# Transformer encoder layer with four token mixers and routed experts

A Trainium2 kernel in Tile, and a series of changes to it. Each change is traced through the code, then its result is given.

The kernel normalizes 256 tokens of width 2048, runs attention, convolution, HGRN and retention mixers from split float32r projections, adds the output projection and normalizes again. A router then assigns tokens to 16 experts with 64 slots each. For each pair of experts, one-hot matmuls gather the rows, `gate_up`, `hidden` and `down` compute the experts, and `scatter` adds the weighted result to `accum`. Expert weights stream through the tiles that `wtile` deals out in turn from `ring_0`, `ring_a` and `ring_b`, and the last pair is finished block by block from `loads` before the closing layer norm. Tile supplies the semaphores and the slot waits, while `tc.manual_schedule` keeps named engines in code order for parts of the kernel.

## The inputs

The reference program's inputs, by name, type and shape:

~~~text
x: float32 [1, 256, 2048]
emb_ln_g: float32 [2048]
emb_ln_b: float32 [2048]
w_in: float32 [1, 2048, 6912]
attn_sink: float32 [1, 8]
conv_w: float32 [1, 3, 512]
hgrn_lb: float32 [1, 512]
hgrn_norm_g: float32 [1, 512]
ret_decay_logit: float32 [1, 2, 4]
ret_norm_g: float32 [1, 512]
w_out: float32 [1, 2048, 2048]
ln1_g: float32 [1, 2048]
ln1_b: float32 [1, 2048]
router_w: float32 [2048, 16]
router_b: float32 [16]
w_gate: float32 [1, 16, 2048, 1024]
w_up: float32 [1, 16, 2048, 1024]
w_down: float32 [1, 16, 1024, 2048]
ln2_g: float32 [1, 2048]
ln2_b: float32 [1, 2048]
~~~

## The kernel

This version passes the check below. Parts that the changes do not touch are left out, as marked.

~~~python
import math
from contextlib import ExitStack
import concourse.bass as bass
import concourse.tile as tile
from concourse import mybir
from concourse._compat import with_exitstack
from concourse.masks import make_identity
F32 = mybir.dt.float32
F32R = mybir.dt.float32r
BF16 = mybir.dt.bfloat16
I8 = mybir.dt.int8
AF = mybir.ActivationFunctionType
ALU = mybir.AluOpType
AX = mybir.AxisListType
PSUM = bass.MemoryType.PSUM
P = 128
S = 256
D = 2048
KD = D // P
NT = S // P
HEADS = 4
A_HEADS = 8
NE = 16
NG = 4
EG = 4
FE = 1024
CAP = 64
OVF_AT = 4
N_RING_0 = 3
N_RING_A = 11
N_RING_B = 2
N_RING = N_RING_0 + N_RING_A + N_RING_B
WINDOW = 128
LN_EPS = 1e-5
HN_EPS = 1e-6
ALPHA = 2.0 ** 0.25
_SPLIT = dict(a_q=512, a_k=128, a_v=128, c_b=512, c_c=512, c_h=512, g_q=512, g_zf=512, g_zb=512,
              g_i=512, g_o=512, r_q=512, r_k=512, r_v=512, r_g=512)
COL = {}
_o = 0
for _n, _w in _SPLIT.items():
    COL[_n] = _o
    _o += _w
Y_ATTN, Y_CONV, Y_HGRN, Y_RET = 0, 4, 8, 12
WARM = (12, 12, 3, 3, 22)
AHEAD = (3, 6, 9, 11, 14, 16, 19, 21, 24, 27, 29)
GATHER = {0: ((0, 2), (2, 2)), 2: ((4, 4),), 4: ((8, 4),), 6: ((12, 4),)}
def view(ap, offset, dims):
    return bass.AP(tensor=ap.tensor, offset=ap.offset + offset,
                   ap=[list(ap.ap[0])] + [list(d) for d in dims])
@with_exitstack
def encoder_kernel(ctx, tc, x, emb_ln_g, emb_ln_b, w_in, attn_sink, conv_w, hgrn_lb, hgrn_norm_g,
# ... lines 53 to 55 left out
    V, A, G, T = nc.vector, nc.scalar, nc.gpsimd, nc.tensor
    const = ctx.enter_context(tc.tile_pool(name="const", bufs=1, side="left"))
    stat = ctx.enter_context(tc.tile_pool(name="stat", bufs=4, side="left"))
    acc_pool = ctx.enter_context(tc.tile_pool(name="ps_acc", bufs=4, space=PSUM))
    mix_ps = ctx.enter_context(tc.tile_pool(name="ps_mix", bufs=4, space=PSUM))
    def bank(name):
        return mix_ps.tile([P, 512], F32, name=name, tag="mix")
    def abank(name):
        return acc_pool.tile([P, 512], F32, name=name, tag="acc")
    w_cm = tc.tile_pool(name="wstage", bufs=1, side="left")
    wp = w_cm.__enter__()
    y_cm = tc.tile_pool(name="ypool", bufs=1, side="left")
    yp = y_cm.__enter__()
    ring_0 = ctx.enter_context(tc.tile_pool(name="ring_0", bufs=1, side="right",
                                             reuse_waits="tile"))
    m_cm = tc.tile_pool(name="mixing", bufs=1, side="right")
    mp = m_cm.__enter__()
    order = tc.manual_schedule(engines={mybir.EngineType.PE, mybir.EngineType.Pool,
                                        mybir.EngineType.SP})
    order.__enter__()
    rings = [(ring_0, N_RING_0)]
    n_ring = [0]
    spare = []
    fetched = []
    def wtile(name):
        if n_ring[0] == N_RING and spare:
            return spare.pop(0)
        i = n_ring[0] % N_RING
        n_ring[0] += 1
        for pool, n in rings:
            if i < n:
                return pool.tile([P, 2048], F32, name=name, tag="w", bufs=n)
            i -= n
    def load_gate_up(e, k0, wi):
        wt = wtile(f"w{wi}_{e}_{k0}").rearrange("p (k f) -> p k f", k=2)
        nc.sync.dma_start(wt, (w_gate, w_up)[wi][0, e, k0 * P:(k0 + 2) * P, :]
                          .rearrange("(k p) f -> p k f", p=P))
        return wt
    def fetch(n):
        for _ in range(n):
            i = len(fetched)
            fetched.append(load_gate_up(0, i // 2 * 2, i % 2))
    x_sb = const.tile([P, NT, D], F32, name="x_sb")
    for t in range(NT):
        for c in range(2):
            nc.sync.dma_start(x_sb[:, t, c * 1024:(c + 1) * 1024],
                              x[0, t * P:(t + 1) * P, c * 1024:(c + 1) * 1024])
    ident = const.tile([P, P], F32, name="ident")
    make_identity(nc, ident)
    half = const.tile([P, 2 * HEADS], F32, name="half")
    G.memset(half[:], -0.5)
    rows_e = mp.tile([32, P], F32, name="rows_e")
    for i, src in enumerate((emb_ln_g, emb_ln_b)):
        A.dma_start(rows_e[16 * i:16 * i + 16, :], src.rearrange("(k p) -> k p", p=P))
    def wdma(src, k0, c0, n, name):
        raw = wp.tile([P, 2, 512], F32, name=f"raw_{name}", tag="raw", bufs=4)
        nc.sync.dma_start(raw[:, :, :n], src[k0 * P:(k0 + 2) * P, c0:c0 + n]
                          .rearrange("(k p) c -> p k c", p=P))
        return raw
    raws = [wdma(w_in[0], k0, COL["g_zf"], 512, f"g_zf{k0}") for k0 in range(0, 8, 2)]
    NROW = 16 * 4 + 12 + 4 * 3
    rows = const.tile([NROW, P], F32, name="rows")
    R_1G, R_1B, R_2G, R_2B, R_CW, R_HG, R_RG, R_LB = 0, 16, 32, 48, 64, 76, 80, 84
    for r0, n, src in ((R_LB, 4, hgrn_lb[0]), (R_1G, 16, ln1_g[0]), (R_1B, 16, ln1_b[0]),
                       (R_2G, 16, ln2_g[0]), (R_2B, 16, ln2_b[0]), (R_HG, 4, hgrn_norm_g[0]),
                       (R_RG, 4, ret_norm_g[0])):
        nc.sync.dma_start(rows[r0:r0 + n, :], src.rearrange("(k p) -> k p", p=P))
    nc.sync.dma_start(rows[R_CW:R_CW + 12, :], conv_w[0].rearrange("w (k p) -> (w k) p", p=P))
    dl_bc = const.tile([P, 8], F32, name="dl_bc")
    nc.sync.dma_start(dl_bc[:], ret_decay_logit.rearrange("o a h -> o (a h)").broadcast_to([P, 8]))
    sink_bc = const.tile([P, A_HEADS], F32, name="sink_bc")
    nc.sync.dma_start(sink_bc[:], attn_sink.broadcast_to([P, A_HEADS]))
    rb_bc = const.tile([P, NE], F32, name="rb_bc")
    nc.sync.dma_start(rb_bc[:], router_b.rearrange("(o e) -> o e", o=1).broadcast_to([P, NE]))
    rw_sb = const.tile([P, KD, NE], F32, name="rw_sb")
    nc.sync.dma_start(rw_sb[:], router_w.rearrange("(k p) e -> p k e", p=P))
    def blk(name):
        return mp.tile([P, 1024], F32, name=name, tag="blk", bufs=10)
    def rstd_of(dst, var, eps):
        n = var.shape[-1]
        G.tensor_scalar(dst, var, float(eps), None, op0=ALU.add)
        G.tensor_tensor(out=dst, in0=dst, in1=half[:, :n], op=ALU.pow)
    def affine(i, dst, src, scale, shift):
        if i % 2:
            A.activation(dst, src, AF.Identity, bias=shift, scale=scale)
        else:
            V.tensor_scalar(dst, src, scale, shift, op0=ALU.mult, op1=ALU.add)
    masks = const.tile([P, 7, P], I8, name="masks")
    slot = const.tile([P, CAP], F32, name="slot")
    tri = const.tile([P, P], BF16, name="tri")
    ones_bf = const.tile([P, P], BF16, name="ones_bf")
    ones = const.tile([P, P], F32, name="ones")
    lower = const.tile([P, 4, 4], I8, name="lower")
    cols = const.tile([P, NROW], F32, name="cols")
    lbs = const.tile([P, 4, 4], F32, name="lbs")
    lg = const.tile([P, 8], F32, name="lg")
    dabs = mp.tile([P, 384], F32, name="dabs")
    rpos = mp.tile([P, 384], F32, name="rpos")
    rneg = mp.tile([P, 384], F32, name="rneg")
    def col(base, k):
        return cols[:, base + k:base + k + 1]
    zmask = mp.tile([P, P], I8, name="zmask")
    def level_masks(levels):
        for i in levels:
            m = 1 << i
            mk = masks[:, i, :].rearrange("p (n m) -> p n m", m=m)
            G.affine_select(out=mk, in_=zmask.rearrange("p (n m) -> p n m", m=m),
                            pattern=[[-m, P // m], [0, m]], compare_op=ALU.is_ge, fill=1.0,
                            base=0, channel_multiplier=1)
            G.affine_select(out=mk, in_=mk, pattern=[[m, P // m], [0, m]], compare_op=ALU.is_ge,
                            fill=1.0, base=m - 1, channel_multiplier=-1)
    def router_masks():
        G.iota(slot[:], pattern=[[1, CAP]], base=1, channel_multiplier=0,
               allow_small_or_imprecise_dtypes=True)
        G.memset(ones_bf[:], 1.0)
        G.affine_select(out=tri[:], in_=ones_bf[:], pattern=[[1, P]], compare_op=ALU.is_gt, fill=0.0,
                        base=0, channel_multiplier=-1)
        G.memset(ones[:], 1.0)
        G.affine_select(out=lower[:], in_=zmask[:, :16].rearrange("p (a b) -> p a b", a=4),
                        pattern=[[-1, 4], [1, 4]], compare_op=ALU.is_ge,
                        fill=1.0, base=0, channel_multiplier=0)
    def distances():
        rel = mp.tile([P, 384], F32, name="rel", tag="dec", bufs=2)
        G.iota(rel[:], pattern=[[1, 384]], base=-P, channel_multiplier=-1,
               allow_small_or_imprecise_dtypes=True)
        far = mp.tile([P, 384], F32, name="far", tag="dec", bufs=2)
        G.tensor_scalar(rpos[:], rel[:], 0.0, None, op0=ALU.max)
        G.tensor_scalar(rneg[:], rel[:], -1.0, 0.0, op0=ALU.mult, op1=ALU.max)
        G.tensor_add(dabs[:], rpos[:], rneg[:])
        G.tensor_scalar(far[:], dabs[:], float(WINDOW), 1e30, op0=ALU.is_gt, op1=ALU.mult)
        G.tensor_add(dabs[:], dabs[:], far[:])
    def keep_warm(n):
        pw = bank("pw")
        for _ in range(n):
            T.matmul(pw[:, :P], ident[:], ident[:], start=True, stop=True)
    start = tc.manual_schedule(engines={mybir.EngineType.DVE, mybir.EngineType.Activation})
    start.__enter__()
    cols_e = mp.tile([P, 32], F32, name="cols_e")
    hT_hi = mp.tile([P, KD, S], F32R, name="hT_hi")
    hT_lo = mp.tile([P, KD, S], F32R, name="hT_lo")
    st_e = stat.tile([P, NT, 4, 6], F32, name="st_e", bufs=1)
    mv_e = stat.tile([P, NT, 2], F32, name="mv_e", bufs=1)
    rs_e = stat.tile([P, NT], F32, name="rs_e", bufs=1)
    nmr_e = stat.tile([P, 1], F32, name="nmr_e", bufs=1)
    h32 = {}
    def x_part(t, c):
        return x_sb[:, t, c * 512:(c + 1) * 512]
    def x_stats(t, cs):
        for c in cs:
            V.bn_stats(out=st_e[:, t, c, :], in_=x_part(t, c))
    def x_mean(t):
        V.bn_aggr(out=mv_e[:, t, :], in_=st_e[:, t].rearrange("p a b -> p (a b)"))
        rstd_of(rs_e[:, t:t + 1], mv_e[:, t, 1:2], LN_EPS)
    def x_norm(t, c):
        sl = x_part(t, c)
        if t == 0:
            A.activation(sl, sl, AF.Identity, bias=nmr_e[:], scale=rs_e[:, 0:1])
        else:
            V.tensor_scalar(sl, sl, mv_e[:, 1, 0:1], rs_e[:, 1:2], op0=ALU.subtract, op1=ALU.mult)
    def x_turn(t, c):
        pt = bank(f"pt_x{t}_{c}")
        for j in range(4):
            k = c * 4 + j
            T.transpose(pt[:, j * P:(j + 1) * P], x_sb[:, t, k * P:(k + 1) * P], ident[:])
        h32[t, c] = pt, blk(f"h32_{t}_{c}")[:, :512].rearrange("p (j t) -> p j t", j=4)
    def x_affine(t, c, js, i):
        pt, h = h32[t, c]
        for j in js:
            k = c * 4 + j
            affine(i, h[:, j, :], pt[:, j * P:(j + 1) * P], cols_e[:, k:k + 1],
                   cols_e[:, 16 + k:17 + k])
    def x_hi(t, c, j0=0, n=4):
        k0 = c * 4 + j0
        A.copy(hT_hi[:, k0:k0 + n, t * P:(t + 1) * P], h32[t, c][1][:, j0:j0 + n, :])
    def x_lo(t, c, j0=0, n=4):
        k0 = c * 4 + j0
        (V if t else G).tensor_tensor(out=hT_lo[:, k0:k0 + n, t * P:(t + 1) * P],
                                      in0=h32[t, c][1][:, j0:j0 + n, :],
                                      in1=hT_hi[:, k0:k0 + n, t * P:(t + 1) * P].bitcast(F32),
                                      op=ALU.subtract)
    def w_hi(raw, n, name):
        his = [wp.tile([P, 512], F32R, name=f"hi_{name}_{kk}", tag="hi", bufs=4) for kk in range(2)]
        for kk in range(2):
            A.copy(his[kk][:, :n], raw[:, kk, :n])
        return his
    def w_lo(raw, his, n, name, kks=(0, 1)):
        los = []
        for kk in kks:
            lo = wp.tile([P, 512], F32R, name=f"lo_{name}_{kk}", tag="lo", bufs=4)
            V.tensor_sub(lo[:, :n], raw[:, kk, :n], his[kk][:, :n].bitcast(F32))
            los.append(lo)
        return los
# ... lines 248 to 267 left out
        def w_split(i):
            raw = raws.pop(0) if raws else wdma(w_in[0], 2 * i, COL["g_zf"], 512, f"g_zf{2 * i}")
            hi = w_hi(raw, 512, f"g_zf{2 * i}")
            return hi, w_lo(raw, hi, 512, f"g_zf{2 * i}")
# ... lines 272 to 324 left out
    def constants():
# ... lines 326 to 336 left out
        lt = mp.tile([P, 3, 8], F32, name="lt")
# ... lines 338 to 354 left out
    def pump():
        while tasks:
            try:
                next(tasks[0])
                return
            except StopIteration:
                tasks.pop(0)
    def drain():
        while tasks:
            pump()
    def wload(src, k0, c0, n, name):
        raw = wdma(src, k0, c0, n, name)
        hi = w_hi(raw, n, name)
        return hi, w_lo(raw, hi, n, name)
    def project(name, ft, tf, chunks=None):
        c0 = COL[name]
        n = ft * P + tf
# ... lines 372 to 393 left out
    y_hi = yp.tile([P, KD, S], F32R, name="y_hi")
    y_lo = yp.tile([P, KD, S], F32R, name="y_lo")
    def split_y(f, src32, n):
        A.copy(y_hi[:, f:f + n, :], src32)
        V.tensor_sub(y_lo[:, f:f + n, :], src32, y_hi[:, f:f + n, :].bitcast(F32))
    def to_y(name, src, f0, gcol):
        y32 = blk(f"y32_{name}").rearrange("p (f s) -> p f s", f=4)
        for fp in range(2):
# ... lines 402 to 415 left out
    def to_tokens(name, acct):
        o = blk(name).rearrange("p (t f) -> p t f", t=NT)
        for t in range(NT):
            A.copy(o[:, t, :], acct[t][:])
        return o
    def silu_gate(name, acct):
        o = blk(f"s_{name}").rearrange("p (t f) -> p t f", t=NT)
        for t in range(NT):
            A.activation(o[:, t, :], acct[t][:], AF.Sigmoid)
            V.tensor_mul(o[:, t, :], o[:, t, :], acct[t][:])
        return o
    QQ = mp.tile([P, 2, HEADS, S], F32, name="QQ", tag="big", bufs=1)
    KK = ring_0.tile([P, 2, HEADS, S], F32, name="KK", tag="w", bufs=N_RING_0)
    TT = []
# ... lines 430 to 453 left out
    def hgrn_levels():
# ... lines 455 to 466 left out
        for lev in range(7):
            m = 1 << lev
            n2 = HEADS * S // (2 * m)
            def part(arr, j, side):
                return view(arr[:, j, 0, :], side * m, [[2 * m, n2], [1, m]])
            def tot(arr, side, n):
                return view(arr[:, 0, :], side * m, [[2 * m, n2], [0, n]])
            km = blk(f"km{m}")
# ... lines 475 to 508 left out
    def hgrn_out(gi, sgo):
        yh = blk("yh").rearrange("p (t f) -> p t f", t=NT)
        for b in range(NT):
# ... lines 512 to 517 left out
            ms = stat.tile([P, HEADS], F32, name=f"ms_h{b}", tag="ms")
            sq = mp.tile([P, 512], F32, name=f"sq_h{b}", tag="tmp", bufs=2)
# ... lines 520 to 542 left out
    def attention(aq, ak, av):
        def scores(g, b):
# ... lines 545 to 559 left out
            mx = stat.tile([P, 4], F32, name=f"mx{b}{g}", tag="mx")
# ... lines 561 to 563 left out
            es = stat.tile([P, 4], F32, name=f"es{b}{g}", tag="es")
# ... lines 565 to 567 left out
            den = stat.tile([P, 4], F32, name=f"den{b}{g}", tag="den")
# ... lines 569 to 576 left out
        def transposed(g, b, sc, pT):
            for hp in range(2):
                pp = bank(f"pp{b}{g}{hp}")
                for hh in range(2):
                    for sb in range(NT):
                        T.transpose(pp[:, (hh * 2 + sb) * P:(hh * 2 + sb + 1) * P],
                                    sc[:, hp * 2 + hh, sb * P:(sb + 1) * P], ident[:])
                V.tensor_copy(pT[hp][:, :, :, b, :], pp.rearrange("p (h s t) -> p h s t", h=2, s=NT))
        def weighted(g, pT):
            po = bank(f"pa{g}")
            for hp in range(2):
                for j in range(2):
                    for sb in range(NT):
                        T.matmul(po[64 * j:64 * j + 64, hp * S:(hp + 1) * S],
                                 av[:, sb, g * 64:(g + 1) * 64],
                                 pT[hp][:, j, sb].rearrange("p b t -> p (b t)"),
                                 start=(sb == 0), stop=(sb == NT - 1))
            split_y(Y_ATTN + 2 * g, po.rearrange("p (f s) -> p f s", f=2), 2)
# ... lines 595 to 625 left out
    def value_rows():
        pt = bank("pt_v")
        for t in range(NT):
            T.transpose(pt[:, t * P:(t + 1) * P], vT[:, t * P:(t + 1) * P], ident[:])
        A.copy(akv[:, 512:768], pt[:, :S])
        yield
    tasks.append(value_rows())
    tasks.append(attention(aq, ak, av))
    for c in range(4):
        for par, op in ((emb_ln_g, ALU.mult), (emb_ln_b, ALU.add)):
            bc = mp.tile([P, 512], F32, name=f"bc{c}{op}", tag="tmp", bufs=2)
# ... lines 637 to 641 left out
    def ret_scores(rq, rk, Aret):
        for h in range(HEADS):
            dec = mp.tile([P, 384], F32, name=f"dec{h}", tag="dec", bufs=2)
# ... lines 645 to 657 left out
    def ret_out(Aret, rv, srg):
        yr = blk("yr").rearrange("p (t f) -> p t f", t=NT)
        for b in range(NT):
            po = bank(f"pr_o{b}")
            for h in range(HEADS):
                o = po[:, h * P:(h + 1) * P]
                for sb in range(NT):
                    T.matmul(o, Aret[:, h, sb, b * P:(b + 1) * P], rv[:, sb, h * P:(h + 1) * P],
                             start=(sb == 0), stop=(sb == NT - 1))
            st = stat.tile([P, HEADS, 6], F32, name=f"st_r{b}", tag="st")
            mv = stat.tile([P, HEADS, 2], F32, name=f"mv_r{b}", tag="mvh")
            for h in range(HEADS):
                V.bn_stats(out=st[:, h, :], in_=po[:, h * P:(h + 1) * P])
                V.bn_aggr(out=mv[:, h, :], in_=st[:, h, :])
            rs = stat.tile([P, HEADS], F32, name=f"rs_r{b}", tag="ms")
            rstd_of(rs[:], mv[:, :, 1], HN_EPS)
            for h in range(HEADS):
                sl = yr[:, b, h * P:(h + 1) * P]
                V.tensor_scalar(sl, po[:, h * P:(h + 1) * P], mv[:, h, 0:1], rs[:, h:h + 1],
                                op0=ALU.subtract, op1=ALU.mult)
            G.tensor_mul(yr[:, b, :], yr[:, b, :], srg[:, b, :])
            yield
        yield
        yield
        yield
        yield
        to_y("r", yr, Y_RET, R_RG)
        yield
# ... lines 686 to 693 left out
    Aret = mp.tile([P, HEADS, NT, S], F32, name="Aret", tag="big", bufs=1)
    tasks.append(ret_scores(rq, rk, Aret))
    _, acct = project("r_v", 0, 512)
    rv = to_tokens("rv", acct)
    _, acct = project("r_g", 0, 512)
    srg = silu_gate("r_g", acct)
    tasks.append(ret_out(Aret, rv, srg))
    fetch(1)
    grw = const.tile([P, KD, 2, NE], F32, name="grw")
    rsum = const.tile([P, 2, NE], F32, name="rsum")
    def router_sums():
        for i, base in ((0, R_1G), (1, R_1B)):
            V.tensor_tensor(out=grw[:, :, i, :], in0=rw_sb[:],
                            in1=cols[:, base:base + KD].rearrange("p (k o) -> p k o", o=1)
                            .to_broadcast([P, KD, NE]), op=ALU.mult)
        ksum = stat.tile([P, 2, NE], F32, name="ksum", tag="ksum", bufs=1)
        V.reduce_sum(ksum[:], grw.rearrange("p k i e -> p i e k"), axis=AX.X)
        yield
        pl = bank("prs")
        T.matmul(pl[:, :2 * NE], ones[:], ksum.rearrange("p i e -> p (i e)"), start=True, stop=True)
        V.tensor_copy(rsum[:, 0, :], pl[:, :NE])
        V.tensor_add(rsum[:, 1, :], pl[:, NE:2 * NE], rb_bc[:])
        yield
    tasks.append(router_sums())
    accs, _ = project("c_c", 4, 0)
    cc = blk("cc").rearrange("p (f s) -> p f s", f=4)
# ... lines 720 to 726 left out
    def convolution():
        for f in range(4):
            w = [col(R_CW, 4 * j + f) for j in range(3)]
            V.tensor_scalar(cv[:, f, 0:1], cc[:, f, 0:1], w[1], None, op0=ALU.mult)
            V.tensor_scalar(cv[:, f, 1:S], cc[:, f, 0:S - 1], w[0], None, op0=ALU.mult)
            V.scalar_tensor_tensor(out=cv[:, f, 1:S], in0=cc[:, f, 1:S], scalar=w[1],
                                   in1=cv[:, f, 1:S], op0=ALU.mult, op1=ALU.add)
            V.scalar_tensor_tensor(out=cv[:, f, 0:S - 1], in0=cc[:, f, 1:S], scalar=w[2],
                                   in1=cv[:, f, 0:S - 1], op0=ALU.mult, op1=ALU.add)
            yield
    tasks.append(convolution())
    accs, _ = project("c_b", 4, 0)
    drain()
    for i in range(2):
        sl = cv[:, 2 * i:2 * i + 2, :].rearrange("p f s -> p (f s)")
        V.tensor_mul(sl, sl, accs[i][:])
        split_y(Y_CONV + 2 * i, cv[:, 2 * i:2 * i + 2, :], 2)
    m_cm.__exit__(None, None, None)
    ring_a = ctx.enter_context(tc.tile_pool(name="ring_a", bufs=1, side="right",
                                             reuse_waits="tile"))
    rings.append((ring_a, N_RING_A))
    pre_cm = tc.tile_pool(name="pre", bufs=1, side="right")
    pre = pre_cm.__enter__()
    st1 = const.tile([P, NT, 4, 6], F32, name="st1")
    rlog = const.tile([P, NT, NE], F32, name="rlog")
    strips = const.tile([P, NE], F32, name="strips")
    V.reduce_sum(strips[:], ident.rearrange("p (j e) -> p e j", j=4)[:, :NE, :], axis=AX.X)
    logT = []
    def router_part(n):
        preT = pre.tile([P, NT, 512], F32, name=f"preT{n}", tag="preT")
# ... lines 757 to 763 left out
        if n == 0:
            logT.append(bank("plogT"))
        for j in range(4):
            T.matmul(logT[0][32 * j:32 * j + 32, :S],
                     grw[:, 4 * n + j].rearrange("p i e -> p (i e)"),
                     preT[:, :, j * P:(j + 1) * P], start=(n == 0), stop=(n == 3))
        yield
    warm = const.tile([P, 1], F32, name="warm")
    A.activation(warm[:], y_hi[:, Y_CONV, 0:1].bitcast(F32), AF.Exp, scale=0.0)
    korder = [8, 10, 12, 14, 0, 2, 4, 6]
    for n in range(4):
        acct = [abank(f"wo{n}_{t}") for t in range(NT)]
        for k0 in korder:
            hi, lo = wload(w_out[0], k0, n * 512, 512, f"o{n}_{k0}")
            step = n * 8 + korder.index(k0)
            if step in AHEAD:
                fetch(1)
            for t in range(NT):
# ... lines 782 to 793 left out
        for t in range(NT):
            V.bn_stats(out=st1[:, t, n, :], in_=x_sb[:, t, n * 512:(n + 1) * 512])
        tasks.append(router_part(n))
    drain()
    logS = pre.tile([P, NT, 512], F32, name="logS", tag="preT")[:, 0, :S]
    V.tensor_copy(logS, logT[0][:, :S])
    pl = bank("plog")
    for t in range(NT):
        T.matmul(pl[:, t * NE:(t + 1) * NE], logS[:, t * P:(t + 1) * P], strips[:], start=True,
                 stop=True)
    keep_warm(WARM[4])
    pre_cm.__exit__(None, None, None)
    y_cm.__exit__(None, None, None)
    w_cm.__exit__(None, None, None)
    ring_b = ctx.enter_context(tc.tile_pool(name="ring_b", bufs=1, side="left", reuse_waits="tile"))
    rings.append((ring_b, N_RING_B))
    mo = ctx.enter_context(tc.tile_pool(name="moe", bufs=2, side="left", reuse_waits="tile"))
    mv1 = const.tile([P, NT, 2], F32, name="mv1")
    for t in range(NT):
        V.bn_aggr(out=mv1[:, t, :], in_=st1[:, t].rearrange("p a b -> p (a b)"))
    rs1 = const.tile([P, NT], F32, name="rs1")
    rstd_of(rs1[:], mv1[:, :, 1], LN_EPS)
    nmr1 = const.tile([P, NT], F32, name="nmr1")
    V.scalar_tensor_tensor(out=nmr1[:], in0=mv1[:, :, 0], scalar=-1.0, in1=rs1[:], op0=ALU.mult,
                           op1=ALU.mult)
    def bc_last(ap2, n):
        return ap2.rearrange("p (a o) -> p a o", o=1).to_broadcast([P, ap2.shape[-1], n])
    rt = const.tile([P, 4, NT], F32, name="rt")
# ... lines 822 to 827 left out
    def rows_norm(c):
        for t in range(NT):
            sl = x_sb[:, t, c * 512:(c + 1) * 512]
            A.activation(sl, sl, AF.Identity, bias=nmr1[:, t:t + 1], scale=rs1[:, t:t + 1])
# ... lines 832 to 839 left out
    prob = const.tile([P, NT, NE], F32, name="prob")
    V.tensor_tensor(out=prob[:], in0=rlog[:], in1=bc_last(rt[:, 1, :], NE), op=ALU.mult)
    cmp2 = mo.tile([P, 512], F32, name="cmp2", tag="hh")
    cmp_a, cmp_b = [cmp2[:, 128 * i:128 * i + 128].rearrange("p (n a b) -> p n a b", a=4, b=4)
                    for i in range(2)]
    def ranks(dst, vals, n):
        other = view(vals, 0, [[4, n], [0, 4], [1, 4]])
        mine = view(vals, 0, [[4, n], [1, 4], [0, 4]])
        V.tensor_tensor(out=cmp_a[:, :n], in0=other, in1=mine, op=ALU.is_gt)
        V.tensor_tensor(out=cmp_b[:, :n], in0=other, in1=mine, op=ALU.is_ge)
        V.copy_predicated(cmp_a[:, :n], view(lower[:], 0, [[0, n], [4, 4], [1, 4]]), cmp_b[:, :n])
        V.reduce_sum(dst, cmp_a[:, :n], axis=AX.X)
    probg = prob.rearrange("p t (g e) -> p (t g) e", g=NG)
    rank = const.tile([P, 8, 4], F32, name="rank")
    ranks(rank[:], prob[:, 0, :], 8)
    comb = const.tile([P, 8, 4], F32, name="comb")
    V.scalar_tensor_tensor(out=comb[:], in0=rank[:], scalar=1.5, in1=probg, op0=ALU.is_lt,
                           op1=ALU.mult)
    V.tensor_scalar(rank[:], rank[:], 1.5, None, op0=ALU.is_lt)
    gsc = const.tile([P, 8], F32, name="gsc")
    V.reduce_sum(gsc[:], comb[:], axis=AX.X)
    grank = const.tile([P, 2, 4], F32, name="grank")
    ranks(grank[:], gsc[:], 2)
    sel = const.tile([P, 8, 4], BF16, name="sel")
# ... lines 864 to 866 left out
    pp = bank("ppos")
    T.matmul(pp[:, :NE], tri[:], sel_te[:, 0, :], start=True, stop=True)
    T.matmul(pp[:, NE:2 * NE], ones_bf[:], sel_te[:, 0, :], start=True, stop=False)
    T.matmul(pp[:, NE:2 * NE], tri[:], sel_te[:, 1, :], start=False, stop=True)
    T.matmul(pp[:, 2 * NE:3 * NE], ones_bf[:], sel_te[:, 0, :], start=True, stop=False)
    T.matmul(pp[:, 2 * NE:3 * NE], ones_bf[:], sel_te[:, 1, :], start=False, stop=True)
    V.scalar_tensor_tensor(out=rank[:], in0=gr8, scalar=0.5, in1=rank[:], op0=ALU.is_lt,
                           op1=ALU.mult)
    sel32 = rank.rearrange("p (t g) e -> p t (g e)", t=NT)
    posm = const.tile([P, NT, NE], F32, name="posm")
    V.scalar_tensor_tensor(out=posm[:], in0=pp[:, :2 * NE].rearrange("p (t e) -> p t e", t=NT),
                           scalar=1.0, in1=sel32, op0=ALU.add, op1=ALU.mult)
    def gather(pr):
        hot = mo.tile([P, NT, 2, CAP], F32, name=f"hot{pr}", tag="hot", bufs=3)
        V.tensor_tensor(out=hot[:], in0=view(slot[:], 0, [[0, NT], [0, 2], [1, CAP]]),
                        in1=view(posm[:, 0, :], 2 * pr, [[NE, NT], [1, 2], [0, CAP]]),
                        op=ALU.is_equal)
        xg = mo.tile([P, KD, P], F32, name=f"xg{pr}", tag="xg")
        def rows_of(k0, n=4):
            pt = bank(f"pg{pr}_{k0}")
            for j in range(n):
                k = k0 + j
                for t in range(NT):
                    T.matmul(pt[:, j * P:(j + 1) * P], x_sb[:, t, k * P:(k + 1) * P],
                             hot[:, t].rearrange("p e s -> p (e s)"), start=(t == 0),
                             stop=(t == NT - 1))
            for j in range(n):
                k = k0 + j
                affine(j, xg[:, k, :], pt[:, j * P:(j + 1) * P], col(R_1G, k), col(R_1B, k))
        return hot, xg, rows_of
    def gate_up(e, xg, before=None):
        ei = e % 2
        pgu = [abank(f"p{n}{e}") for n in ("g", "u")]
        for k0 in range(0, KD, 2):
            if before is not None:
                before(k0)
            for wi in range(2):
                i = k0 + wi
                wt = fetched[i] if e == 0 and i < len(fetched) else load_gate_up(e, k0, wi)
                for kk in range(2):
                    k = k0 + kk
                    for hf in range(2):
                        T.matmul(pgu[wi][64 * hf:64 * hf + 64, :], xg[:, k, ei * CAP:(ei + 1) * CAP],
                                 wt[:, kk, hf * 512:(hf + 1) * 512], start=(k == 0),
                                 stop=(k == KD - 1))
        return pgu
    hot, xg, rows_of = gather(0)
    accum = mo.tile([P, NT, D], F32, name="accum_w", tag="accum", bufs=1)
    spare += [mo.tile([P, D], F32, name="yy_w", tag="yy", bufs=1)[:],
              mo.tile([P, D], F32, name="xg_w", tag="xg")[:], accum[:, 0, :], accum[:, 1, :]]
    pgu = gate_up(0, xg, lambda k0: [rows_of(*kn) for kn in GATHER.get(k0, ())])
    order.__exit__(None, None, None)
    comb_te = comb.rearrange("p (t g) e -> p t (g e)", t=NT)
    V.reduce_max(rt[:, 2, :], gsc.rearrange("p (t g) -> p t g", t=NT), axis=AX.X)
# ... lines 921 to 923 left out
    cmax = const.tile([P, 1], F32, name="cmax")
    V.reduce_max(cmax[:], pp[:, 2 * NE:3 * NE], axis=AX.X)
    cmax_i = const.tile([P, 1], mybir.dt.int32, name="cmax_i")
    V.tensor_copy(cmax_i[:], cmax[:])
    crest = const.tile([P, NT, NE], F32, name="crest")
    V.scalar_tensor_tensor(out=crest[:], in0=posm[:], scalar=CAP + 0.5, in1=comb_te, op0=ALU.is_gt,
                           op1=ALU.mult)
    def bcast_row(name, base, c):
        pb = bank(name)
        for j in range(4):
            r = base + c * 4 + j
            T.matmul(pb[:, j * P:(j + 1) * P], ident[:NROW, r:r + 1].to_broadcast([NROW, P]),
                     rows[:], start=True, stop=True)
        return pb
    def start_accum():
        for c in range(4):
            sl = slice(c * 512, (c + 1) * 512)
            pb = bcast_row(f"b1g{c}", R_1G, c)
            for t in range(NT):
                V.scalar_tensor_tensor(out=accum[:, t, sl], in0=x_sb[:, t, sl], scalar=ALPHA,
                                       in1=pb[:], op0=ALU.mult, op1=ALU.mult)
            pb = bcast_row(f"b1b{c}", R_1B, c)
            for t in range(NT):
                V.scalar_tensor_tensor(out=accum[:, t, sl], in0=pb[:], scalar=ALPHA,
                                       in1=accum[:, t, sl], op0=ALU.mult, op1=ALU.add)
    eid = const.tile([P, NE], F32, name="eid")
    G.iota(eid[:], pattern=[[1, NE]], base=0, channel_multiplier=0,
           allow_small_or_imprecise_dtypes=True)
    def overflow(t, ht):
# ... lines 953 to 960 left out
        cur = const.tile([P, 1], F32, name=f"ocur{t}")
        V.memset(cur[:], 0.0)
        with tc.For_i(0, NE, 1) as e:
            oh = mo.tile([P, NE], F32, name=f"ooh{t}", tag="ct")
            ce = mo.tile([P, 1], F32, name=f"oce{t}", tag="ct")
            V.scalar_tensor_tensor(out=oh[:], in0=eid[:], scalar=cur[:, 0:1], in1=crest[:, t, :],
                                   op0=ALU.is_equal, op1=ALU.mult)
            V.reduce_sum(ce[:], oh[:], axis=AX.X)
            V.tensor_scalar(cur[:], cur[:], 1.0, None, op0=ALU.add)
            hid = mo.tile([P, 8, P], F32, name=f"ohid{t}", tag="yy", bufs=1)
            def ow(src, name):
                wt = mo.tile([P, 512], F32, name=name, tag="hh")
                nc.sync.dma_start(wt.rearrange("p (o f) -> p o f", o=1),
                                  src.rearrange("o p f -> p o f"))
                return wt
            for fh in range(2):
                pgu = [abank(f"op{n}{t}{fh}") for n in ("g", "u")]
                for k in range(KD):
                    for wi, w in ((0, w_gate), (1, w_up)):
                        wt = ow(w[0, bass.ds(e, 1), k * P:(k + 1) * P, fh * 512:(fh + 1) * 512],
                                f"ow{t}{wi}_{fh}_{k}")
                        for f in range(4):
                            T.matmul(pgu[wi][:, f * P:(f + 1) * P], wt[:, f * P:(f + 1) * P],
                                     ht[:, k, :], start=(k == 0 and f == 0), stop=(k == KD - 1),
                                     skip_group_check=True)
                hv = hid[:, fh * 4:fh * 4 + 4, :].rearrange("p f s -> p (f s)")
                A.activation(hv, pgu[0][:], AF.Sigmoid)
                V.tensor_mul(hv, hv, pgu[0][:])
                V.tensor_mul(hv, hv, pgu[1][:])
            for c in range(4):
                po = bank(f"opo{t}{c}")
# ... lines 992 to 998 left out
    def hidden(e, pgu, tag="hT"):
        hh = mo.tile([P, 512], F32, name=f"hh{e}", tag="hh")
        A.activation(hh[:], pgu[0][:], AF.Sigmoid)
        V.tensor_mul(hh[:], hh[:], pgu[0][:])
        V.tensor_mul(hh[:], hh[:], pgu[1][:])
        pt = bank(f"pht{e}")
        for j in range(4):
            T.transpose(pt[:, j * P:(j + 1) * P], hh[:, j * P:(j + 1) * P], ident[:])
        hT = mo.tile([P, 4, P], F32, name=f"hT{e}", tag=tag, bufs=1)
        A.copy(hT.rearrange("p j s -> p (j s)"), pt[:])
        return hT
    def down(e, hT, yy):
        p0 = 64 * (e % 2)
        pd = [abank(f"pd{b}{e}") for b in range(2)]
        for fc in range(8):
            wt = wtile(f"wd_{e}_{fc}")
            nc.sync.dma_start(wt[:], w_down[0, e, fc * P:(fc + 1) * P, :])
            hf, j = fc // 4, fc % 4
            for b in range(2):
                for dh in range(2):
                    T.matmul(pd[b][64 * dh:64 * dh + 64, :], hT[:, j, 64 * hf:64 * hf + 64],
                             wt[:, (2 * b + dh) * 512:(2 * b + dh + 1) * 512], start=(fc == 0),
                             stop=(fc == 7))
        for b in range(2):
            for dh in range(2):
                dst = yy[p0:p0 + 64, (2 * b + dh) * 512:(2 * b + dh + 1) * 512]
                (A.copy if dh else V.tensor_copy)(dst, pd[b][64 * dh:64 * dh + 64, :])
    def weights_of(pr, hot):
        hc = mo.tile([P, NT, 2, CAP], F32, name=f"hc{pr}", tag="hot", bufs=3)
        for i in range(2):
            V.tensor_tensor(out=hc[:, :, i, :], in0=hot[:, :, i, :],
                            in1=view(comb[:, 0, :], 2 * pr + i, [[NE, NT], [0, CAP]]), op=ALU.mult)
        pt = bank(f"pct{pr}")
        for t in range(NT):
            T.transpose(pt[:, t * P:(t + 1) * P], hc[:, t].rearrange("p e s -> p (e s)"), ident[:])
        ct = mo.tile([P, S], F32, name=f"ct{pr}", tag="ct")
        V.tensor_copy(ct[:], pt[:, :S])
        return ct
    def scatter(name, ct, yy):
        for c in range(4):
            for t in range(NT):
                ps = bank(f"psc{name}_{t}{c}")
                T.matmul(ps[:], ct[:, t * P:(t + 1) * P], yy[:, c * 512:(c + 1) * 512], start=True,
                         stop=True)
                sl = accum[:, t, c * 512:(c + 1) * 512]
                V.tensor_add(sl, sl, ps[:])
    NP = NE // 2
    pending = None
    for pr in range(NP):
        if pr == OVF_AT:
            scatter(*pending)
            pending = None
            n_max = nc.values_load(cmax_i[0:1, 0:1])
            with tc.If(n_max > CAP):
                ht = mo.tile([P, KD, P], F32, name="ohT", tag="xg")
                for t in range(NT):
                    overflow(t, ht)
        lastp = pr == NP - 1
        if pr > 0:
            pgu = gate_up(2 * pr, xg)
        ct = weights_of(pr, hot)
        hT = hidden(2 * pr, pgu)
        if pending is not None:
            scatter(*pending)
        if not lastp:
            yy = mo.tile([P, D], F32, name=f"yy{pr}", tag="yy", bufs=1)
            down(2 * pr, hT, yy)
        if pr == 0:
            accum = mo.tile([P, NT, D], F32, name="accum", tag="accum", bufs=1)
            start_accum()
        if lastp:
            g2b2 = []
            def before(k0):
                if k0 in (8, 12):
                    gb = wtile(f"ln2_{k0}")
                    for i in range(4):
                        pb = bcast_row(f"b2{k0}{i}", R_2G if k0 == 8 else R_2B, i)
                        A.copy(gb[:, i * 512:(i + 1) * 512], pb[:])
                    g2b2.append(gb)
            pgu = gate_up(2 * pr + 1, xg, before)
        else:
            pgu = gate_up(2 * pr + 1, xg)
            hot_n, xg_n, rows_of = gather(pr + 1)
            for k0 in range(0, KD, 4):
                rows_of(k0)
        hT2 = hidden(2 * pr + 1, pgu, "yy" if lastp else "hT")
        if not lastp:
            down(2 * pr + 1, hT2, yy)
            pending = (f"{pr}", ct, yy)
            hot, xg = hot_n, xg_n
    st2 = const.tile([P, NT, 8, 6], F32, name="st2")
    hTs = (hT, hT2)
    blocks = [(0, 512), (512, 512), (1024, 512), (1536, 256), (1792, 256)]
    def pieces_of(b):
        if b < 4:
            return [[(ei, q * 4, 4) for ei in range(2)] for q in range(2)]
        return [[(0, 0, 4)], [(0, 4, 4)], [(1, 0, 4)], [(1, 4, 4)]]
    loads = {}
    for b, (c0, w) in enumerate(blocks):
        for pieces in pieces_of(b):
            for ei, k0, n in pieces:
                wt = wtile(f"wl{b}_{ei}{k0}")[:, :n * w].rearrange("p (k f) -> p k f", k=n)
                nc.sync.dma_start(wt, w_down[0, NE - 2 + ei, k0 * P:(k0 + n) * P, c0:c0 + w]
                                  .rearrange("(k p) f -> p k f", p=P))
                loads[b, ei, k0] = wt
    def last_scatter(b, pd):
        c0, w = blocks[b]
        yl = mo.tile([P, 512], F32, name=f"yl{b}", tag="hh")[:, :w]
        A.copy(yl, pd[:, :w])
        ps = bank(f"psl{b}0")
        for t in range(NT):
            if w == 512 and t:
                ps = bank(f"psl{b}1")
            o = 0 if w == 512 else t * w
            T.matmul(ps[:, o:o + w], ct[:, t * P:(t + 1) * P], yl, start=True, stop=True)
            if w == 512:
                sl = accum[:, t, c0:c0 + w]
                V.tensor_add(sl, sl, ps[:])
        if w < 512:
            sl = accum[:, :, c0:c0 + w]
            V.tensor_add(sl, sl, ps.rearrange("p (t f) -> p t f", t=NT))
        for t in range(NT):
            for i in range(c0 // S, (c0 + w) // S):
                V.bn_stats(out=st2[:, t, i, :], in_=accum[:, t, i * S:(i + 1) * S])
    pds = []
    with tc.manual_schedule(engines={mybir.EngineType.PE}):
        for b, (c0, w) in enumerate(blocks):
            pds.append(abank(f"pdl{b}"))
            for i, pieces in enumerate(pieces_of(b)):
                for j in range(pieces[0][2]):
# ... lines 1129 to 1136 left out
    mv2 = const.tile([P, NT, 2], F32, name="mv2")
# ... lines 1138 to 1142 left out
    rs2 = const.tile([P, NT], F32, name="rs2")
    rstd_of(rs2[:], mv2[:, :, 1], LN_EPS)
    nmr2 = const.tile([P, NT], F32, name="nmr2")
    parts = {i: (accum[:, i // 4, i % 4 * 512:(i % 4 + 1) * 512], slice(i % 4 * 512, (i % 4 + 1) * 512),
                 i // 4) for i in range(2 * 4)}
    def center_gain(i):
        sl, cs, t = parts[i]
        V.scalar_tensor_tensor(out=sl, in0=sl, scalar=mv2[:, t, 0:1], in1=g2b2[0][:, cs],
                               op0=ALU.subtract, op1=ALU.mult)
    def scale_shift(i):
        sl, cs, t = parts[i]
        V.scalar_tensor_tensor(out=sl, in0=sl, scalar=rs2[:, t:t + 1], in1=g2b2[1][:, cs],
                               op0=ALU.mult, op1=ALU.add)
    def norm(i):
        sl, cs, t = parts[i]
        A.activation(sl, sl, AF.Identity, bias=nmr2[:, t:t + 1], scale=rs2[:, t:t + 1])
    def gain(i, eng):
        sl, cs, t = parts[i]
        eng.tensor_mul(sl, sl, g2b2[0][:, cs])
    def shift(i, eng):
        sl, cs, t = parts[i]
        eng.tensor_add(sl, sl, g2b2[1][:, cs])
    def store(i):
        sl, cs, t = parts[i]
        nc.sync.dma_start(out[0, t * P:(t + 1) * P, cs], sl)
# ... lines 1168 to 1196 left out
_INS = ['x', 'emb_ln_g', 'emb_ln_b', 'w_in', 'attn_sink', 'conv_w', 'hgrn_lb', 'hgrn_norm_g',
        'ret_decay_logit', 'ret_norm_g', 'w_out', 'ln1_g', 'ln1_b', 'router_w', 'router_b',
        'w_gate', 'w_up', 'w_down', 'ln2_g', 'ln2_b']
def kernel(**inputs):
# ... lines 1201 to 1205 left out
    for name in _INS:
        a = np.ascontiguousarray(inputs[name])
        arrays[f"in_{name}"] = a
        args.append(nc.dram_tensor(f"in_{name}", a.shape, mybir.dt.from_np(a.dtype),
                                   kind="ExternalInput").ap())
    args.append(nc.dram_tensor("out_0", (1, S, D), F32, kind="ExternalOutput").ap())
# ... lines 1212 to 1216 left out
~~~

## The check

Each version is built for the chip and then run in the instruction-level simulator with its race detector on. The run must end, and the outputs must be finite and agree with the reference within bounds. A version can fail by a data race (a PSUM bank conflict among them), a semaphore race, a deadlock, NaN or inf, wrong values, a read of memory that it has not written, or a refusal by the build. The simulator fills memory that was never written with NaN and refuses most reads of bytes that still belong to an earlier tile. Tile gives a tile its slot at its first write; tiles of one tag take their slots in the order in which the code first writes them, while other ready work may be reordered; a deadlock over slots is found when the kernel is built.

## Change 1, to the kernel above

~~~diff
--- before.py
+++ after.py
@@ -1038,7 +1038,7 @@
         for c in range(4):
             for t in range(NT):
                 ps = bank(f"psc{name}_{t}{c}")
-                T.matmul(ps[:], ct[:, t * P:(t + 1) * P], yy[:, c * 512:(c + 1) * 512], start=True,
+                T.matmul(ps[:], ct[:n, t * P:(t + 1) * P], yy[:n, c * 512:(c + 1) * 512], start=True,
                          stop=True)
                 sl = accum[:, t, c * 512:(c + 1) * 512]
                 V.tensor_add(sl, sl, ps[:])
~~~

The change slices the two matmul operands in `scatter` to their first `n` partitions, `ct[:n, ...]` and `yy[:n, ...]`, where before all partitions were used. Two things are to be checked: whether the `n` that `scatter` resolves when it is called holds the intended row count, and whether the rows contracted include every slot of both experts that `accum` must receive.

`scatter(name, ct, yy)` takes no argument called `n` and binds none, so the name is looked up in the enclosing kernel function when `scatter` runs. There `for r0, n, src in` leaves 4, and the output-projection loop `for n in range(4):` later leaves 3. `for ei, k0, n in pieces:` rebinds it only after the pair loop has made its seven `scatter(*pending)` calls. The slices are therefore `ct[:3, ...]` and `yy[:3, ...]`, a count left over from an unrelated loop.

`weights_of` transposes `hc[:, t].rearrange("p e s -> p (e s)")`, so row 64·i + s of `ct` is slot s of expert 2·pr + i. `down` fills `yy` from `p0 = 64 * (e % 2)` in the same layout. The Trainium skill's page "TensorE: Matmul & The Clock Gate" gives a matmul as `lhsT.T @ rhs`, a sum over the partitions.

All 128 rows belong to that sum. Three keep slots 0 to 2 of the even expert and drop its other 61 slots and all 64 of the odd expert, for pairs 0 to 6. `accum` stays finite but lacks most of the expert output.

Verdict: it gives wrong values.

Result: the version gave wrong values.

~~~text
output 0 (1, 256, 2048): relative error 2.077e-01 (under 2e-2 is asked for); farthest at (0, 37, 1711): 48.9443473815918 for 76.04134368896484
~~~

## Change 2, to the kernel above

~~~diff
--- before.py
+++ after.py
@@ -1004,7 +1004,7 @@
         pt = bank(f"pht{e}")
         for j in range(4):
             T.transpose(pt[:, j * P:(j + 1) * P], hh[:, j * P:(j + 1) * P], ident[:])
-        hT = mo.tile([P, 4, P], F32, name=f"hT{e}", tag=tag, bufs=1)
+        hT = mo.tile([P, 4, P], F32, name=f"hT{e}", tag="hT", bufs=1)
         A.copy(hT.rearrange("p j s -> p (j s)"), pt[:])
         return hT
     def down(e, hT, yy):
~~~

The change makes `hidden` allocate `hT` under the tag "hT" on every call, so the `tag` argument, "yy" for the last expert, is no longer used. Two things are to be checked: whether the last pair's `hT` and `hT2`, both kept in `hTs`, can share the tag's single buffer, and whether the PE order of the final blocks lets `hT2` be written before it is read.

In the last pair, `hT = hidden(2 * pr, pgu)` puts expert 14 in the only "hT" slot. `if not lastp` skips `down`, so this tile is kept for the final blocks through `hTs = (hT, hT2)`. `hT2` now asks for the same tag with `bufs=1`, so its `A.copy` must wait for the last read of expert 14's tile. `pieces_of` gives every block pieces with `ei` 0, and for block 4 they are `[(0, 0, 4)]` and `[(0, 4, 4)]`. The slot stays occupied into block 4.

The final loop runs under `tc.manual_schedule(engines={mybir.EngineType.PE})`, so PE takes the blocks in code order. The first pieces of block 0 are `(0, 0, 4)` and `(1, 0, 4)`, and the second needs `hT2`.

Block 0 waits for the copy into `hT2`, the copy waits for the one slot, the slot waits for block 4, and block 4 stands behind block 0. The weight loads stop with it: of 16 ring slots `g2b2` keeps two, so 14 of 20 loads fit. The circle cannot open, and the build stops.

Verdict: it deadlocks.

Result: the version deadlocked.

~~~text
DeadlockException: Deadlock detected!
Tile hT15_9720 (needed by I-9721, InstTensorCopy from kernel.py::1008) is waiting for a slot of tag 'hT' of pool 'moe' (bufs=1); all of that tag's slots are held by hT14_9537.
Tile wl3_04_9751 (needed by I-9752, InstDMACopy from kernel.py::1101) is waiting for a slot of tag 'w' of pool 'ring_a' (bufs=11); all of that tag's slots are held by ln2_12_9662, ln2_8_9613, wl1_04_9735, wl1_10_9733, wl1_14_9737, wl2_00_9739, wl2_04_9743, wl2_10_9741, wl2_14_9745, wl3_00_9747, wl3_10_9749.
Tile wl4_00_9755 (needed by I-9756, InstDMACopy from kernel.py::1101) is waiting for a slot of tag 'w' of pool 'ring_b' (bufs=2); all of that tag's slots are held by wl0_00_9723, wl0_10_9725.
[cut]
~~~

## Change 3, to the kernel above

~~~diff
--- before.py
+++ after.py
@@ -29,7 +29,8 @@
 N_RING_0 = 3
 N_RING_A = 11
 N_RING_B = 2
-N_RING = N_RING_0 + N_RING_A + N_RING_B
+N_RING_C = 1
+N_RING = N_RING_0 + N_RING_A + N_RING_B + N_RING_C
 WINDOW = 128
 LN_EPS = 1e-5
 HN_EPS = 1e-6
@@ -43,7 +44,7 @@
     _o += _w
 Y_ATTN, Y_CONV, Y_HGRN, Y_RET = 0, 4, 8, 12
 WARM = (12, 12, 3, 3, 22)
-AHEAD = (3, 6, 9, 11, 14, 16, 19, 21, 24, 27, 29)
+AHEAD = (3, 6, 9, 11, 14, 16, 19, 21, 24, 27, 28, 30, 31)
 GATHER = {0: ((0, 2), (2, 2)), 2: ((4, 4),), 4: ((8, 4),), 6: ((12, 4),)}
 def view(ap, offset, dims):
     return bass.AP(tensor=ap.tensor, offset=ap.offset + offset,
@@ -62,6 +63,7 @@
         return mix_ps.tile([P, 512], F32, name=name, tag="mix")
     def abank(name):
         return acc_pool.tile([P, 512], F32, name=name, tag="acc")
+    ring_b = ctx.enter_context(tc.tile_pool(name="ring_b", bufs=1, side="left", reuse_waits="tile"))
     w_cm = tc.tile_pool(name="wstage", bufs=1, side="left")
     wp = w_cm.__enter__()
     y_cm = tc.tile_pool(name="ypool", bufs=1, side="left")
@@ -107,11 +109,15 @@
     rows_e = mp.tile([32, P], F32, name="rows_e")
     for i, src in enumerate((emb_ln_g, emb_ln_b)):
         A.dma_start(rows_e[16 * i:16 * i + 16, :], src.rearrange("(k p) -> k p", p=P))
+    w_raw = [None]
     def wdma(src, k0, c0, n, name):
-        raw = wp.tile([P, 2, 512], F32, name=f"raw_{name}", tag="raw", bufs=4)
-        nc.sync.dma_start(raw[:, :, :n], src[k0 * P:(k0 + 2) * P, c0:c0 + n]
-                          .rearrange("(k p) c -> p k c", p=P))
-        return raw
+        if k0 % 4 == 0:
+            raw = ring_b.tile([P, 4, 512], F32, name=f"raw_{name}", tag="w", bufs=N_RING_B)
+            for h in range(0, 4, 2):
+                nc.sync.dma_start(raw[:, h:h + 2, :n], src[(k0 + h) * P:(k0 + h + 2) * P, c0:c0 + n]
+                                  .rearrange("(k p) c -> p k c", p=P))
+            w_raw[0] = raw
+        return w_raw[0][:, k0 % 4:k0 % 4 + 2, :]
     raws = [wdma(w_in[0], k0, COL["g_zf"], 512, f"g_zf{k0}") for k0 in range(0, 8, 2)]
     NROW = 16 * 4 + 12 + 4 * 3
     rows = const.tile([NROW, P], F32, name="rows")
@@ -127,7 +133,7 @@
     nc.sync.dma_start(sink_bc[:], attn_sink.broadcast_to([P, A_HEADS]))
     rb_bc = const.tile([P, NE], F32, name="rb_bc")
     nc.sync.dma_start(rb_bc[:], router_b.rearrange("(o e) -> o e", o=1).broadcast_to([P, NE]))
-    rw_sb = const.tile([P, KD, NE], F32, name="rw_sb")
+    rw_sb = wp.tile([P, KD, NE], F32, name="rw_sb")
     nc.sync.dma_start(rw_sb[:], router_w.rearrange("(k p) e -> p k e", p=P))
     def blk(name):
         return mp.tile([P, 1024], F32, name=name, tag="blk", bufs=10)
@@ -140,11 +146,11 @@
             A.activation(dst, src, AF.Identity, bias=shift, scale=scale)
         else:
             V.tensor_scalar(dst, src, scale, shift, op0=ALU.mult, op1=ALU.add)
-    masks = const.tile([P, 7, P], I8, name="masks")
+    masks = wp.tile([P, 7, P], I8, name="masks")
     slot = const.tile([P, CAP], F32, name="slot")
     tri = const.tile([P, P], BF16, name="tri")
     ones_bf = const.tile([P, P], BF16, name="ones_bf")
-    ones = const.tile([P, P], F32, name="ones")
+    ones = wp.tile([P, P], F32, name="ones")
     lower = const.tile([P, 4, 4], I8, name="lower")
     cols = const.tile([P, NROW], F32, name="cols")
     lbs = const.tile([P, 4, 4], F32, name="lbs")
@@ -699,7 +705,7 @@
     srg = silu_gate("r_g", acct)
     tasks.append(ret_out(Aret, rv, srg))
     fetch(1)
-    grw = const.tile([P, KD, 2, NE], F32, name="grw")
+    grw = wp.tile([P, KD, 2, NE], F32, name="grw")
     rsum = const.tile([P, 2, NE], F32, name="rsum")
     def router_sums():
         for i, base in ((0, R_1G), (1, R_1B)):
@@ -744,7 +750,7 @@
     m_cm.__exit__(None, None, None)
     ring_a = ctx.enter_context(tc.tile_pool(name="ring_a", bufs=1, side="right",
                                              reuse_waits="tile"))
-    rings.append((ring_a, N_RING_A))
+    rings += [(ring_a, N_RING_A), (ring_b, N_RING_B)]
     pre_cm = tc.tile_pool(name="pre", bufs=1, side="right")
     pre = pre_cm.__enter__()
     st1 = const.tile([P, NT, 4, 6], F32, name="st1")
@@ -805,8 +811,8 @@
     pre_cm.__exit__(None, None, None)
     y_cm.__exit__(None, None, None)
     w_cm.__exit__(None, None, None)
-    ring_b = ctx.enter_context(tc.tile_pool(name="ring_b", bufs=1, side="left", reuse_waits="tile"))
-    rings.append((ring_b, N_RING_B))
+    ring_c = ctx.enter_context(tc.tile_pool(name="ring_c", bufs=1, side="left", reuse_waits="tile"))
+    rings.append((ring_c, N_RING_C))
     mo = ctx.enter_context(tc.tile_pool(name="moe", bufs=2, side="left", reuse_waits="tile"))
     mv1 = const.tile([P, NT, 2], F32, name="mv1")
     for t in range(NT):
@@ -877,7 +883,7 @@
     V.scalar_tensor_tensor(out=posm[:], in0=pp[:, :2 * NE].rearrange("p (t e) -> p t e", t=NT),
                            scalar=1.0, in1=sel32, op0=ALU.add, op1=ALU.mult)
     def gather(pr):
-        hot = mo.tile([P, NT, 2, CAP], F32, name=f"hot{pr}", tag="hot", bufs=3)
+        hot = mo.tile([P, NT, 2, CAP], F32, name=f"hot{pr}", tag="hot", bufs=2)
         V.tensor_tensor(out=hot[:], in0=view(slot[:], 0, [[0, NT], [0, 2], [1, CAP]]),
                         in1=view(posm[:, 0, :], 2 * pr, [[NE, NT], [1, 2], [0, CAP]]),
                         op=ALU.is_equal)
@@ -1024,7 +1030,7 @@
                 dst = yy[p0:p0 + 64, (2 * b + dh) * 512:(2 * b + dh + 1) * 512]
                 (A.copy if dh else V.tensor_copy)(dst, pd[b][64 * dh:64 * dh + 64, :])
     def weights_of(pr, hot):
-        hc = mo.tile([P, NT, 2, CAP], F32, name=f"hc{pr}", tag="hot", bufs=3)
+        hc = mo.tile([P, NT, 2, CAP], F32, name=f"hc{pr}", tag="hot", bufs=2)
         for i in range(2):
             V.tensor_tensor(out=hc[:, :, i, :], in0=hot[:, :, i, :],
                             in1=view(comb[:, 0, :], 2 * pr + i, [[NE, NT], [0, CAP]]), op=ALU.mult)
~~~

The change opens `ring_b` early to stage raw weights, adds a one-slot `ring_c`, fetches further ahead, moves several constants into `wp` and gives "hot" two buffers. Two things are to be checked: whether every `wdma` call with `k0 % 4 == 2` finds its own rows in `w_raw`, and whether each ring slot, `ring_c` included, is released before its next tile while `g2b2` stays live.

`raws` calls `wdma` with `k0` 0, 2, 4, 6, and `korder` is `[8, 10, 12, 14, 0, 2, 4, 6]`. Each multiple of 4 is followed directly by its successor. The first call of a pair loads four row blocks and stores the tile in `w_raw[0]`, and the second returns blocks 2 and 3 of it. These calls get their own rows.

`wtile` now counts modulo 17, and remainder 16 is `ring_c`. Experts 0 to 13 make 16 + 8 calls each, four of which return `spare` uncounted: 14·24 − 4 = 332. Expert 14's `gate_up` makes 348, and expert 15's `k0` 0 to 6 makes 356. The first `ln2` tile is thus number 356 = 20·17 + 16, in `ring_c`. Four loads, the second `ln2` tile and four loads follow, so the final loads start at 366. The eighth, `b` 1, `ei` 1, `k0` 4, is 373 = 21·17 + 16, also `ring_c`.

`center_gain` and `gain` read `g2b2[0]` against `accum`, columns 512 to 1023 included. `last_scatter` of block 1 must add there first, which needs the eighth load. The load waits for one slot, the slot for the gain, the gain for block 1, and block 1 for the load.

Verdict: it deadlocks.

Result: the version deadlocked.

~~~text
DeadlockException: Deadlock detected!
Tile wl1_14_9668 (needed by I-9669, InstDMACopy from kernel.py::1107) is waiting for a slot of tag 'w' of pool 'ring_c' (bufs=1); all of that tag's slots are held by ln2_8_9544.
If the tiles on a line above must be live at the same time, raise bufs= for their tag or give some of them another tag.
  line 1218, in kernel: with tile.TileContext(nc) as tc:
~~~

## Change 4, to the kernel above

~~~diff
--- before.py
+++ after.py
@@ -29,7 +29,8 @@
 N_RING_0 = 3
 N_RING_A = 11
 N_RING_B = 2
-N_RING = N_RING_0 + N_RING_A + N_RING_B
+N_RING_C = 1
+N_RING = N_RING_0 + N_RING_A + N_RING_B + N_RING_C
 WINDOW = 128
 LN_EPS = 1e-5
 HN_EPS = 1e-6
@@ -43,7 +44,7 @@
     _o += _w
 Y_ATTN, Y_CONV, Y_HGRN, Y_RET = 0, 4, 8, 12
 WARM = (12, 12, 3, 3, 22)
-AHEAD = (3, 6, 9, 11, 14, 16, 19, 21, 24, 27, 29)
+AHEAD = (3, 6, 9, 11, 14, 16, 19, 21, 24, 27, 28, 30, 31)
 GATHER = {0: ((0, 2), (2, 2)), 2: ((4, 4),), 4: ((8, 4),), 6: ((12, 4),)}
 def view(ap, offset, dims):
     return bass.AP(tensor=ap.tensor, offset=ap.offset + offset,
@@ -62,6 +63,7 @@
         return mix_ps.tile([P, 512], F32, name=name, tag="mix")
     def abank(name):
         return acc_pool.tile([P, 512], F32, name=name, tag="acc")
+    ring_b = ctx.enter_context(tc.tile_pool(name="ring_b", bufs=1, side="left", reuse_waits="tile"))
     w_cm = tc.tile_pool(name="wstage", bufs=1, side="left")
     wp = w_cm.__enter__()
     y_cm = tc.tile_pool(name="ypool", bufs=1, side="left")
@@ -107,11 +109,15 @@
     rows_e = mp.tile([32, P], F32, name="rows_e")
     for i, src in enumerate((emb_ln_g, emb_ln_b)):
         A.dma_start(rows_e[16 * i:16 * i + 16, :], src.rearrange("(k p) -> k p", p=P))
+    w_raw = [None]
     def wdma(src, k0, c0, n, name):
-        raw = wp.tile([P, 2, 512], F32, name=f"raw_{name}", tag="raw", bufs=4)
-        nc.sync.dma_start(raw[:, :, :n], src[k0 * P:(k0 + 2) * P, c0:c0 + n]
-                          .rearrange("(k p) c -> p k c", p=P))
-        return raw
+        if k0 % 4 == 0:
+            raw = ring_b.tile([P, 4, 512], F32, name=f"raw_{name}", tag="w", bufs=N_RING_B)
+            for h in range(0, 4, 2):
+                nc.sync.dma_start(raw[:, h:h + 2, :n], src[(k0 + h) * P:(k0 + h + 2) * P, c0:c0 + n]
+                                  .rearrange("(k p) c -> p k c", p=P))
+            w_raw[0] = raw
+        return w_raw[0][:, k0 % 4:k0 % 4 + 2, :]
     raws = [wdma(w_in[0], k0, COL["g_zf"], 512, f"g_zf{k0}") for k0 in range(0, 8, 2)]
     NROW = 16 * 4 + 12 + 4 * 3
     rows = const.tile([NROW, P], F32, name="rows")
@@ -127,7 +133,7 @@
     nc.sync.dma_start(sink_bc[:], attn_sink.broadcast_to([P, A_HEADS]))
     rb_bc = const.tile([P, NE], F32, name="rb_bc")
     nc.sync.dma_start(rb_bc[:], router_b.rearrange("(o e) -> o e", o=1).broadcast_to([P, NE]))
-    rw_sb = const.tile([P, KD, NE], F32, name="rw_sb")
+    rw_sb = wp.tile([P, KD, NE], F32, name="rw_sb")
     nc.sync.dma_start(rw_sb[:], router_w.rearrange("(k p) e -> p k e", p=P))
     def blk(name):
         return mp.tile([P, 1024], F32, name=name, tag="blk", bufs=10)
@@ -140,11 +146,11 @@
             A.activation(dst, src, AF.Identity, bias=shift, scale=scale)
         else:
             V.tensor_scalar(dst, src, scale, shift, op0=ALU.mult, op1=ALU.add)
-    masks = const.tile([P, 7, P], I8, name="masks")
+    masks = wp.tile([P, 7, P], I8, name="masks")
     slot = const.tile([P, CAP], F32, name="slot")
     tri = const.tile([P, P], BF16, name="tri")
     ones_bf = const.tile([P, P], BF16, name="ones_bf")
-    ones = const.tile([P, P], F32, name="ones")
+    ones = wp.tile([P, P], F32, name="ones")
     lower = const.tile([P, 4, 4], I8, name="lower")
     cols = const.tile([P, NROW], F32, name="cols")
     lbs = const.tile([P, 4, 4], F32, name="lbs")
@@ -699,7 +705,7 @@
     srg = silu_gate("r_g", acct)
     tasks.append(ret_out(Aret, rv, srg))
     fetch(1)
-    grw = const.tile([P, KD, 2, NE], F32, name="grw")
+    grw = wp.tile([P, KD, 2, NE], F32, name="grw")
     rsum = const.tile([P, 2, NE], F32, name="rsum")
     def router_sums():
         for i, base in ((0, R_1G), (1, R_1B)):
@@ -744,7 +750,7 @@
     m_cm.__exit__(None, None, None)
     ring_a = ctx.enter_context(tc.tile_pool(name="ring_a", bufs=1, side="right",
                                              reuse_waits="tile"))
-    rings.append((ring_a, N_RING_A))
+    rings += [(ring_a, N_RING_A), (ring_b, N_RING_B)]
     pre_cm = tc.tile_pool(name="pre", bufs=1, side="right")
     pre = pre_cm.__enter__()
     st1 = const.tile([P, NT, 4, 6], F32, name="st1")
@@ -805,8 +811,8 @@
     pre_cm.__exit__(None, None, None)
     y_cm.__exit__(None, None, None)
     w_cm.__exit__(None, None, None)
-    ring_b = ctx.enter_context(tc.tile_pool(name="ring_b", bufs=1, side="left", reuse_waits="tile"))
-    rings.append((ring_b, N_RING_B))
+    ring_c = ctx.enter_context(tc.tile_pool(name="ring_c", bufs=1, side="left", reuse_waits="tile"))
+    rings.append((ring_c, N_RING_C))
     mo = ctx.enter_context(tc.tile_pool(name="moe", bufs=2, side="left", reuse_waits="tile"))
     mv1 = const.tile([P, NT, 2], F32, name="mv1")
     for t in range(NT):
@@ -877,7 +883,7 @@
     V.scalar_tensor_tensor(out=posm[:], in0=pp[:, :2 * NE].rearrange("p (t e) -> p t e", t=NT),
                            scalar=1.0, in1=sel32, op0=ALU.add, op1=ALU.mult)
     def gather(pr):
-        hot = mo.tile([P, NT, 2, CAP], F32, name=f"hot{pr}", tag="hot", bufs=3)
+        hot = mo.tile([P, NT, 2, CAP], F32, name=f"hot{pr}", tag="hot", bufs=2)
         V.tensor_tensor(out=hot[:], in0=view(slot[:], 0, [[0, NT], [0, 2], [1, CAP]]),
                         in1=view(posm[:, 0, :], 2 * pr, [[NE, NT], [1, 2], [0, CAP]]),
                         op=ALU.is_equal)
@@ -1004,7 +1010,8 @@
         pt = bank(f"pht{e}")
         for j in range(4):
             T.transpose(pt[:, j * P:(j + 1) * P], hh[:, j * P:(j + 1) * P], ident[:])
-        hT = mo.tile([P, 4, P], F32, name=f"hT{e}", tag=tag, bufs=1)
+        hT = mo.tile([P, 4, P], F32, name=f"hT{e}", tag=tag,
+                     bufs=2 if tag == "xg" else 1)
         A.copy(hT.rearrange("p j s -> p (j s)"), pt[:])
         return hT
     def down(e, hT, yy):
@@ -1024,7 +1031,7 @@
                 dst = yy[p0:p0 + 64, (2 * b + dh) * 512:(2 * b + dh + 1) * 512]
                 (A.copy if dh else V.tensor_copy)(dst, pd[b][64 * dh:64 * dh + 64, :])
     def weights_of(pr, hot):
-        hc = mo.tile([P, NT, 2, CAP], F32, name=f"hc{pr}", tag="hot", bufs=3)
+        hc = mo.tile([P, NT, 2, CAP], F32, name=f"hc{pr}", tag="hot", bufs=2)
         for i in range(2):
             V.tensor_tensor(out=hc[:, :, i, :], in0=hot[:, :, i, :],
                             in1=view(comb[:, 0, :], 2 * pr + i, [[NE, NT], [0, CAP]]), op=ALU.mult)
@@ -1081,7 +1088,7 @@
             hot_n, xg_n, rows_of = gather(pr + 1)
             for k0 in range(0, KD, 4):
                 rows_of(k0)
-        hT2 = hidden(2 * pr + 1, pgu, "yy" if lastp else "hT")
+        hT2 = hidden(2 * pr + 1, pgu, "xg" if lastp else "hT")
         if not lastp:
             down(2 * pr + 1, hT2, yy)
             pending = (f"{pr}", ct, yy)
~~~

The change stages raw weights in an early `ring_b`, adds a one-slot `ring_c`, moves constants into `wp`, gives "hot" two buffers and places the last `hT2` under "xg". Two things are to be checked: whether the ring slots given to the `ln2` tiles leave later `wtile` loads a slot that comes free, and whether an "xg" slot is free when `hT2` is first written.

With `N_RING` at 17, ring position 16 is `ring_c`, one slot. `wtile` has counted 14·24 − 4 = 332 calls when expert 14 starts, because the four `spare` returns add nothing. Sixteen for expert 14 and eight for expert 15's `k0` 0 to 6 give 356, and 356 mod 17 is 16, so the gain tile `g2b2[0]` fills `ring_c`. Nine more calls, the other `ln2` tile among them, bring the count to 366. The last load of block 1, piece `(1, 4, 4)`, is number 373, and 373 mod 17 is 16 as well.

That load waits for `g2b2[0]` to be released. Its readers `center_gain` and `gain` work on `accum`, whose columns 512 to 1023 first need block 1's `V.tensor_add(sl, sl, ps[:])`. That sum needs the matmuls on the waiting load, so the tile in the slot stays until the tile that waits for the slot has been loaded and read.

"xg" has two slots. When `hT2` is written, one holds pair 7's rows. The other held pair 6's, last read by expert 13's `gate_up`, so it is free and its 8 KiB hold the 2 KiB tile. The build still stops at `ring_c`.

Verdict: it deadlocks.

Result: the version deadlocked.

~~~text
DeadlockException: Deadlock detected!
Tile wl1_14_9668 (needed by I-9669, InstDMACopy from kernel.py::1108) is waiting for a slot of tag 'w' of pool 'ring_c' (bufs=1); all of that tag's slots are held by ln2_8_9544.
If the tiles on a line above must be live at the same time, raise bufs= for their tag or give some of them another tag.
  line 1219, in kernel: with tile.TileContext(nc) as tc:
~~~
